# A change to a kernel

A Trainium2 kernel in Tile for eight cores. Each change is traced through the code before it is run; then its result is given, and at the end why.

## The inputs

From the reference program:

~~~python
D_MODEL = 2048
BATCH = 1
SEQ = 1024
DEPTH = 1
N_META = 16
D_ATTN = D_MODEL // 2
D_LRU = D_MODEL // 2
N_HEADS = 8
HEAD_DIM = D_ATTN // (2 * N_HEADS)
V_DIM = 2 * HEAD_DIM
N_LRU_BLOCKS = 8
LRU_BLOCK = D_LRU // N_LRU_BLOCKS
CONV_WIDTH = 4
LRU_C = 8.0
N_BUCKETS = 32
MAX_DISTANCE = 128
Q_BLOCK = 128
NORM_EPS = 1e-6
SUBLN_EPS = 1e-5
D_IN = 4 * D_ATTN + 2 * D_LRU
NEG_INF = -1e30
kernel_name = "hymba_diffattn_rglru_block"
_first_inputs = setup_float32
_narrow_inputs = setup_float32
~~~

The reference program's inputs, by name, type and shape, before any split over the cores:

~~~text
x: bfloat16 [1, 1024, 2048]
meta_tokens: bfloat16 [16, 2048]
rel_bias: bfloat16 [32, 8]
norm_g: bfloat16 [1, 2048]
w_in: bfloat16 [1, 2048, 6144]
conv_w: bfloat16 [1, 4, 1024]
conv_b: bfloat16 [1, 1024]
w_a: bfloat16 [1, 8, 128, 128]
b_a: bfloat16 [1, 1024]
w_x: bfloat16 [1, 8, 128, 128]
b_x: bfloat16 [1, 1024]
lru_lambda: bfloat16 [1, 1024]
lam_q1: bfloat16 [1, 64]
lam_k1: bfloat16 [1, 64]
lam_q2: bfloat16 [1, 64]
lam_k2: bfloat16 [1, 64]
subln_g: bfloat16 [1, 128]
w_out: bfloat16 [1, 2048, 2048]
final_g: bfloat16 [2048]
~~~

## The kernel

This version passes the check below.

~~~python
import math
import numpy as np
from concourse import mybir
import concourse.bass as bass
from concourse.masks import make_identity
BF = mybir.dt.bfloat16
F32 = mybir.dt.float32
ACT = mybir.ActivationFunctionType
ALU = mybir.AluOpType
AX = mybir.AxisListType
G = [list(range(8))]
W8 = ("core_a", "core_b", "hbm")
D = 2048
KT = 16
NM = 16
NT = 8
def input_shard_spec():
    return {
        "rel_bias": (None, W8),
        "conv_w": (None, None, W8),
        "conv_b": (None, W8),
        "b_a": (None, W8),
        "b_x": (None, W8),
        "lru_lambda": (None, W8),
        "w_a": (None, W8, None, None),
        "w_x": (None, W8, None, None),
        "w_out": (None, None, W8),
        "final_g": (W8,),
    }
def buckets():
    d = np.arange(128)
    big = 16 + (np.log(np.maximum(d, 1).astype(np.float32) / np.float32(16)) / np.float32(math.log(8.0)) * np.float32(16)).astype(np.int32)
    return np.where(d < 16, d, np.minimum(big, 31))
def kernel(tc, ins, outs):
    nc = tc.nc
    out = outs[0]
    x = ins["x"][0]
    pid = nc.sync.partition_id()
    from contextlib import ExitStack
    es = ExitStack()
    with es:
        cst = es.enter_context(tc.sbuf_pool(name="cst", bufs=1))
        wk = es.enter_context(tc.sbuf_pool(name="wk", bufs=2))
        ps = es.enter_context(tc.psum_pool(name="ps", bufs=4))
        att_all = [cst.tile([128, 8, 128], BF, name=f"att_all{j}") for j in range(NT)]
        CH = [(0, 2), (2, 5), (5, 8)]
        rec_all = [cst.tile([128, 8, (b - a) * 128], BF, name=f"rec_all{i}") for i, (a, b) in enumerate(CH)]
        z_all = [cst.tile([128, 8, 129], F32, name=f"z_all{j}") for j in range(NT)]
        cc = es.enter_context(tc.collective(replica_groups=G, shared_outs=[t[:] for t in att_all + rec_all + z_all], sems=19))
        sems = list(cc.sems)
        def allgather(dst, src):
            s = sems.pop()
            inc = cc.remote_dma_broadcast_einops(dst[:], src, remote_sem=s, repeat="R p f -> S p R f")
            cc.wait_inc(s, inc, acquire=[dst[:]])
        ident = cst.tile([128, 128], BF, name="ident")
        make_identity(nc, ident[:])
        identf = cst.tile([128, 128], F32, name="identf")
        make_identity(nc, identf[:])
        anti = cst.tile([128, 128], BF, name="anti")
        nc.gpsimd.memset(anti[:], 0.0)
        nc.gpsimd.affine_select(out=anti[:], in_=anti[:], compare_op=ALU.not_equal, fill=1.0, base=-127,
                                pattern=[[1, 128]], channel_multiplier=1)
        ones = cst.tile([128, 128], F32, name="ones")
        nc.vector.memset(ones[:], 1.0)
        mhalf = cst.tile([128, 1], F32, name="mhalf")
        nc.vector.memset(mhalf[:], -0.5)
        xts = {}
        def load_x(j):
            t = wk.tile([128, D], BF, name="xt", bufs=4)
            nc.sync.dma_start(out=t[:], in_=x[j * 128:(j + 1) * 128, :])
            xts[j] = t
        wt = cst.tile([128, KT, 6, 128], BF, name="wt")
        wv = ins["w_in"][0].rearrange("(k p) (s c) -> p k s c", p=128, s=6)
        def load_w(s):
            nc.sync.dma_start(out=wt[:, :, s, :], in_=wv[:, :, s, bass.ds(pid * 128, 128)])
        pr = cst.tile([25, 128], BF, name="pr")
        xm = cst.tile([NM, D], BF, name="xm")
        lams = cst.tile([128, 4, 64], BF, name="lams")
        rb_row = cst.tile([1, 32], BF, name="rb_row")
        wa = cst.tile([128, 2, 128], BF, name="wa")
        load_x(0)
        nc.scalar.dma_start(out=pr[0:16, :], in_=ins["norm_g"][0].rearrange("(k p) -> k p", p=128))
        nc.scalar.dma_start(out=xm[:], in_=ins["meta_tokens"][:, :])
        nc.sync.dma_start(out=rb_row[:], in_=ins["rel_bias"][:, :].rearrange("a b -> b a"))
        nc.sync.dma_start(out=pr[16:20, :], in_=ins["conv_w"][0])
        for i, n in enumerate(["conv_b", "b_a", "b_x", "lru_lambda", "subln_g"]):
            (nc.scalar if i < 3 else nc.sync).dma_start(out=pr[20 + i:21 + i, :], in_=ins[n][:, :])
        load_w(4)
        load_x(1)
        load_w(5)
        for i, n in enumerate(["lam_q1", "lam_k1", "lam_q2", "lam_k2"]):
            nc.gpsimd.dma_start(out=lams[:, i, :], in_=ins[n][0].partition_broadcast(128))
        nc.gpsimd.dma_start(out=wa[:, 0, :], in_=ins["w_a"][0, 0])
        nc.gpsimd.dma_start(out=wa[:, 1, :], in_=ins["w_x"][0, 0])
        load_w(1)
        load_w(0)
        load_x(2)
        load_w(2)
        load_w(3)
        load_x(3)
        prg = ps.tile([128, 16], BF, name="bk")
        nc.tensor.transpose(prg[:], pr[0:16, :], ident[0:16, 0:16])
        gcol = cst.tile([128, KT], F32, name="gcol")
        nc.vector.tensor_copy(gcol[:], prg[:])
        prp = ps.tile([128, 25], BF, name="bk")
        nc.tensor.transpose(prp[:], pr[:], ident[0:25, 0:25])
        prm = cst.tile([128, 25], F32, name="prm")
        nc.vector.tensor_copy(prm[:], prp[:])
        cw = [prm[:, 16 + i:17 + i] for i in range(4)]
        cb = prm[:, 20:21]
        hb = cst.tile([128, 2], F32, name="hb")
        nc.vector.tensor_scalar(hb[:], prm[:, 21:23], 0.5, None, ALU.mult)
        hba, hbx = hb[:, 0:1], hb[:, 1:2]
        gsub = cst.tile([128, 1], F32, name="gsub")
        nc.vector.tensor_scalar(gsub[:], prm[:, 24:25], 0.4, None, ALU.mult)
        sp = cst.tile([128, 4], F32, name="sp")
        nl = prm[:, 23:24]
        nc.vector.scalar_tensor_tensor(sp[:, 0:1], nl, -1.0, nl, ALU.mult, ALU.max)
        nc.scalar.activation(sp[:, 1:2], sp[:, 0:1], ACT.Exp, scale=-1.0)
        nc.scalar.activation(sp[:, 2:3], sp[:, 1:2], ACT.Ln, bias=1.0)
        nc.vector.tensor_scalar(sp[:, 3:4], nl, -1.0, 0.0, ALU.mult, ALU.max)
        sp4 = cst.tile([128, 2], F32, name="sp4")
        nc.vector.scalar_tensor_tensor(sp4[:, 0:1], sp[:, 2:3], 1.0, sp[:, 3:4], ALU.mult, ALU.add)
        nc.vector.tensor_scalar(sp4[:, 1:2], sp4[:, 0:1], -4.0, None, ALU.mult)
        nc.vector.tensor_scalar(sp4[:, 0:1], sp4[:, 0:1], 4.0, None, ALU.mult)
        p4, m4 = sp4[:, 0:1], sp4[:, 1:2]
        lt = cst.tile([128, 2, 64], F32, name="lt")
        ls = cst.tile([128, 4], F32, name="ls")
        nlam = cst.tile([128, 1], F32, name="nlam")
        for i in range(2):
            nc.vector.tensor_tensor(lt[:, i, :], lams[:, 2 * i, :], lams[:, 2 * i + 1, :], ALU.mult)
        nc.vector.reduce_sum(ls[:, 0:2], lt[:], axis=AX.X)
        nc.scalar.activation(ls[:, 2:4], ls[:, 0:2], ACT.Exp)
        nc.vector.scalar_tensor_tensor(nlam[:], ls[:, 3:4], -0.2, ls[:, 2:3], ALU.add, ALU.subtract)
        rb = cst.tile([1, 32], F32, name="rb")
        nc.gpsimd.tensor_copy(rb[:], rb_row[:])
        nc.gpsimd.tensor_scalar(rb[:], rb[:], rb[:, 31:32], None, ALU.subtract)
        rtab = cst.tile([1, 367], BF, name="rtab")
        nc.gpsimd.memset(rtab[:], 0.0)
        nc.gpsimd.memset(rtab[:, 240:367], -1e30)
        bk = buckets()
        for b in range(31):
            ds_ = np.nonzero(bk == b)[0]
            lo, hi = 239 - int(ds_[-1]), 240 - int(ds_[0])
            nc.gpsimd.tensor_copy(rtab[:, lo:hi], rb[:, b:b + 1].to_broadcast([1, hi - lo]))
        rdram = nc.dram_tensor("rdram", [1, 367], BF)
        nc.gpsimd.dma_start(out=rdram[:, :], in_=rtab[:])
        bwin = cst.tile([128, 240], BF, name="bwin")
        rsrc = rdram[:, :]
        nc.gpsimd.dma_start(out=bwin[:], in_=bass.AP(rsrc.tensor, rsrc.offset, [[1, 128], [1, 240]]))
        def fold_g(s, ns=1):
            for k in range(KT):
                w_ = wt[:, k, s:s + ns, :]
                nc.vector.tensor_scalar(w_, w_, gcol[:, k:k + 1], None, ALU.mult)
        hT = cst.tile([128, KT, 1040], BF, name="hT")
        rs = cst.tile([128, NT + 1, 4], F32, name="rs")
        RB = cst.tile([128, 1040], F32, name="RB")
        junk = cst.tile([128, D // 2], BF, name="junk")
        def norm(src, n, col, i, eng):
            tp = ps.tile([128, KT, 128], BF, name="s", bufs=2)
            for k in range(KT):
                nc.tensor.transpose(tp[:, k, 0:n], src[0:n, k * 128:(k + 1) * 128], ident[0:n, 0:n])
            nc.scalar.copy(hT[:, 0:6, col:col + n], tp[:, 0:6, 0:n])
            nc.vector.tensor_copy(hT[:, 6:16, col:col + n], tp[:, 6:16, 0:n])
            ss, r = rs[0:n, i, 0:1], rs[0:n, i, 1:2]
            for q in range(2):
                sc, acc = src[0:n, q * 1024:(q + 1) * 1024], rs[0:n, i, 2 + q:3 + q]
                if eng == 0:
                    nc.scalar.activation(junk[0:n, :], sc, ACT.Square, accum_out=acc)
                else:
                    nc.vector.tensor_tensor_reduce(junk[0:n, :], sc, sc, 1.0, 0.0, ALU.mult, ALU.add, acc)
            nc.vector.tensor_tensor(ss, rs[0:n, i, 2:3], rs[0:n, i, 3:4], ALU.add)
            nc.vector.tensor_scalar(ss, ss, 1.0 / D, 1e-6, ALU.mult, ALU.add)
            nc.gpsimd.tensor_tensor(r, ss, mhalf[0:n, :], ALU.pow)
            nc.vector.tensor_scalar(rs[0:n, i, 2:3], r, 0.5, None, ALU.mult)
            dg = wk.tile([128, 128], F32, name="dg")
            nc.vector.tensor_scalar(dg[0:n, 0:n], identf[0:n, 0:n], r, None, ALU.mult)
            bp = ps.tile([128, n], F32, name="bk")
            nc.tensor.matmul(bp[:], lhsT=ones[0:n, :], rhs=dg[0:n, 0:n], start=True, stop=True)
            nc.scalar.copy(RB[:, col:col + n], bp[:])
        kT = cst.tile([128, 1040], BF, name="kT")
        qT = cst.tile([128, 1024], BF, name="qT")
        V = cst.tile([128, NT, 128], BF, name="V")
        Vm = cst.tile([NM, 128], BF, name="Vm")
        SG = cst.tile([128, NT, 128], BF, name="SG")
        uT = cst.tile([128, 3 + 1040], BF, name="uT")
        nc.vector.memset(uT[:, 0:3], 0.0)
        def proj_T(s, c0, n):
            p = ps.tile([128, n], F32, name="bk")
            for k in range(KT):
                nc.tensor.matmul(p[:], lhsT=wt[:, k, s, :], rhs=hT[:, k, c0:c0 + n], start=k == 0, stop=k == KT - 1)
            return p
        def proj_vg(j):
            p = ps.tile([128, 256], F32, name="bk")
            for k in range(KT):
                nc.tensor.matmul(p[:], lhsT=hT[:, k, NM + j * 128:NM + (j + 1) * 128], rhs=wt[:, k, 2:4, :], start=k == 0, stop=k == KT - 1)
            nc.vector.tensor_scalar(V[:, j, :], p[:, 0:128], rs[:, j, 1:2], None, ALU.mult)
            tg = wk.tile([128, 128], F32, name="tg")
            nc.scalar.activation(tg[:], p[:, 128:256], ACT.Tanh, scale=rs[:, j, 2:3])
            nc.vector.scalar_tensor_tensor(SG[:, j, :], tg[:], 1.0, p[:, 128:256], ALU.add, ALU.mult)
        def proj_vmeta():
            p = ps.tile([NM, 128], F32, name="bk")
            for k in range(KT):
                nc.tensor.matmul(p[:], lhsT=hT[:, k, 0:NM], rhs=wt[:, k, 2, :], start=k == 0, stop=k == KT - 1)
            nc.vector.tensor_scalar(Vm[:], p[:], rs[0:NM, NT, 1:2], None, ALU.mult)
        hprev = [None]
        def lru(ci, a0, b0, gl):
            s0 = 0 if ci == 0 else NM + a0 * 128
            s1 = NM + b0 * 128
            n = s1 - s0
            nr = (b0 - a0) * 128
            off = n - nr
            cv = wk.tile([128, 400], F32, name="cv", bufs=1)[:, 0:n]
            cvb = wk.tile([128, 400], BF, name="cvb")[:, 0:n]
            nc.scalar.activation(cv, uT[:, s0:s0 + n], ACT.Identity, scale=cw[0], bias=cb)
            nc.vector.scalar_tensor_tensor(cv, uT[:, s0 + 1:s0 + 1 + n], cw[1], cv, ALU.mult, ALU.add)
            nc.vector.scalar_tensor_tensor(cv, uT[:, s0 + 2:s0 + 2 + n], cw[2], cv, ALU.mult, ALU.add)
            nc.vector.scalar_tensor_tensor(cvb, uT[:, s0 + 3:s0 + 3 + n], cw[3], cv, ALU.mult, ALU.add)
            pa = ps.tile([128, n], F32, name="bk")
            nc.tensor.matmul(pa[:], lhsT=wa[:, 0, :], rhs=cvb, start=True, stop=True)
            px = ps.tile([128, n], F32, name="bk")
            nc.tensor.matmul(px[:], lhsT=wa[:, 1, :], rhs=cvb, start=True, stop=True)
            ta = wk.tile([128, 400], F32, name="ta", bufs=1)[:, 0:n]
            ti = wk.tile([128, 400], F32, name="ti", bufs=1)[:, 0:n]
            nc.scalar.activation(ta, pa[:], ACT.Tanh, scale=0.5, bias=hba)
            nc.scalar.activation(ti, px[:], ACT.Tanh, scale=0.5, bias=hbx)
            a = wk.tile([128, 400], F32, name="a", bufs=1)[:, 0:n]
            nc.scalar.activation(a, ta, ACT.Exp, scale=m4, bias=m4)
            nc.scalar.activation(ta, ta, ACT.Tanh, scale=p4, bias=p4)
            a2 = wk.tile([128, 400], F32, name="cv", bufs=1)[:, 0:n]
            nc.scalar.activation(a2, a, ACT.Square)
            nc.vector.scalar_tensor_tensor(a2, a2, 1.0, ta, ALU.add, ALU.mult)
            nc.scalar.activation(a2, a2, ACT.Sqrt)
            if ci == 0:
                nc.gpsimd.memset(a2[:, 0:1], 1.0)
            nc.vector.scalar_tensor_tensor(ti, ti, 1.0, cvb, ALU.add, ALU.mult)
            nc.vector.scalar_tensor_tensor(ti, ti, 0.5, a2, ALU.mult, ALU.mult)
            h = wk.tile([128, 400], F32, name="hs", bufs=1)[:, 0:n]
            nc.vector.tensor_tensor_scan(h, a, ti, 0.0 if hprev[0] is None else hprev[0], ALU.mult, ALU.add)
            hl = wk.tile([128, 1], F32, name="hl")
            nc.vector.tensor_copy(hl[:], h[:, n - 1:n])
            hprev[0] = hl[:]
            tg = wk.tile([128, 400], BF, name="tgl", bufs=1)[:, 0:nr]
            nc.scalar.activation(tg, gl, ACT.Tanh, scale=0.5)
            nc.vector.scalar_tensor_tensor(tg, tg, 1.0, gl, ALU.add, ALU.mult)
            rc = wk.tile([128, 384], BF, name="rc")[:, 0:nr]
            nc.vector.scalar_tensor_tensor(rc, h[:, off:n], 0.5, tg, ALU.mult, ALU.mult)
            allgather(rec_all[ci], rc)
        def attention(j):
            L = 128 * (j + 1)
            N = L + NM
            split = N > 1024
            S, X = [], []
            for m in range(2):
                S.append(ps.tile([128, 1024], F32, name="s", bufs=2))
                X.append(ps.tile([128, NM], F32, name="bk") if split else None)
            segs = [([S[0][:, c:min(c + 512, N)], S[1][:, c:min(c + 512, N)]], c, min(512, N - c)) for c in range(0, min(N, 1024), 512)]
            if split:
                segs.append(([X[0][:], X[1][:]], 1024, NM))
            wc = max(0, 128 * j - 96)
            win = [(wc, N - wc, 240 - (N - wc))]
            for dst, c, w in segs:
                for m in range(2):
                    pr_ = slice(64 * m, 64 * m + 64)
                    hit = any(max(c, wc) < min(c + w, wc + ww) for wc, ww, _ in win)
                    nc.tensor.matmul(dst[m], lhsT=qT[pr_, j * 128:(j + 1) * 128], rhs=kT[pr_, c:c + w], start=True, stop=not hit)
            for wc, ww, b0 in win:
                for dst, c, w in segs:
                    lo, hi = max(c, wc), min(c + w, wc + ww)
                    if lo >= hi:
                        continue
                    for m in range(2):
                        nc.tensor.matmul(dst[m][:, lo - c:hi - c], lhsT=anti[:], rhs=bwin[:, b0 + lo - wc:b0 + hi - wc],
                                         start=False, stop=True)
            M = min(N, 1024)
            st = wk.tile([128, 16], F32, name="ast")
            E = []
            for m in range(2):
                nm = st[:, m:m + 1]
                nc.vector.reduce_max(nm, S[m][:, 0:M], axis=AX.X, negate=True)
                if split:
                    nc.vector.reduce_max(st[:, 4 + m:5 + m], X[m][:], axis=AX.X, negate=True)
                    nc.vector.tensor_tensor(nm, nm, st[:, 4 + m:5 + m], ALU.min)
                e = wk.tile([128, 1040], BF, name=f"e{m}")
                nc.scalar.activation(e[:, 0:M], S[m][:, 0:M], ACT.Exp, bias=nm, accum_out=st[:, 2 + m:3 + m])
                if split:
                    nc.scalar.activation(e[:, M:N], X[m][:], ACT.Exp, bias=nm, accum_out=st[:, 6 + m:7 + m])
                    nc.vector.tensor_tensor(st[:, 2 + m:3 + m], st[:, 2 + m:3 + m], st[:, 6 + m:7 + m], ALU.add)
                E.append(e)
            l1, l2 = st[:, 2:3], st[:, 3:4]
            nc.vector.reciprocal(st[:, 8:9], l2)
            nc.vector.scalar_tensor_tensor(st[:, 9:10], l1, nlam[:], st[:, 8:9], ALU.mult, ALU.mult)
            nc.vector.scalar_tensor_tensor(st[:, 10:11], l1, 1e-5, l1, ALU.mult, ALU.mult)
            P = E[0]
            nc.vector.tensor_scalar(E[1][:, 0:N], E[1][:, 0:N], st[:, 9:10], None, ALU.mult)
            nc.vector.tensor_tensor(P[:, 0:N], E[1][:, 0:N], E[0][:, 0:N], ALU.add)
            PT = wk.tile([128, NT, 128], BF, name="PT")
            PTm = wk.tile([NM, 128], BF, name="PTm")
            b = 0
            while b <= j:
                nb = min(4, j + 1 - b)
                tp = ps.tile([128, 4, 128], BF, name="bk")
                for i in range(nb):
                    nc.tensor.transpose(tp[:, i, :], P[:, NM + (b + i) * 128:NM + (b + i + 1) * 128], ident[:])
                if b == 0:
                    nc.scalar.copy(PT[:, b:b + nb, :], tp[:, 0:nb, :])
                else:
                    nc.vector.tensor_copy(PT[:, b:b + nb, :], tp[:, 0:nb, :])
                b += nb
            tp = ps.tile([NM, 128], BF, name="bk")
            nc.tensor.transpose(tp[:], P[:, 0:NM], ident[:])
            nc.vector.tensor_copy(PTm[:], tp[:])
            O = ps.tile([128, 128], F32, name="bk")
            for b in range(j + 1):
                nc.tensor.matmul(O[:], lhsT=PT[:, b, :], rhs=V[:, b, :], start=b == 0, stop=False)
            nc.tensor.matmul(O[:], lhsT=PTm[:], rhs=Vm[:], start=False, stop=True)
            sq = wk.tile([128, 128], F32, name="sq")
            nc.scalar.activation(sq[:], O[:], ACT.Square, accum_out=st[:, 11:12])
            nc.vector.scalar_tensor_tensor(st[:, 12:13], st[:, 11:12], 1.0 / 128, st[:, 10:11], ALU.mult, ALU.add)
            nc.gpsimd.tensor_tensor(st[:, 14:15], st[:, 12:13], mhalf[:], ALU.pow)
            nc.vector.tensor_tensor(st[:, 13:14], st[:, 14:15], rs[:, j, 1:2], ALU.mult)
            an = wk.tile([128, 128], BF, name="an")
            nc.vector.scalar_tensor_tensor(an[:], O[:], st[:, 13:14], SG[:, j, :], ALU.mult, ALU.mult)
            tp = ps.tile([128, 128], BF, name="bk")
            nc.tensor.transpose(tp[:], an[:], ident[:])
            at = wk.tile([128, 128], BF, name="at")
            nc.vector.tensor_scalar(at[:], tp[:], gsub[:], None, ALU.mult)
            allgather(att_all[j], at[:])
        wo = cst.tile([128, KT, 256], BF, name="wo")
        xs = cst.tile([128, NT, 256], BF, name="xs")
        fg = cst.tile([128, 256], BF, name="fg")
        def load_out():
            nc.sync.dma_start(out=wo[:], in_=ins["w_out"][0].rearrange("(k p) c -> p k c", p=128))
            nc.sync.dma_start(out=xs[:], in_=x.rearrange("(t p) d -> p t d", p=128)[:, :, bass.ds(pid * 256, 256)])
            nc.sync.dma_start(out=fg[:], in_=ins["final_g"][:].partition_broadcast(128))
        def outproj(j):
            ci = [i for i, (a, b) in enumerate(CH) if a <= j < b][0]
            o = (j - CH[ci][0]) * 128
            p = ps.tile([128, 256], F32, name="bk")
            for r in range(8):
                nc.tensor.matmul(p[:], lhsT=rec_all[ci][:, r, o:o + 128], rhs=wo[:, 8 + r, :], start=r == 0, stop=False)
            for r in range(8):
                nc.tensor.matmul(p[:], lhsT=att_all[j][:, r, :], rhs=wo[:, r, :], start=False, stop=r == 7)
            y = wk.tile([128, 256], F32, name="y")
            nc.vector.tensor_tensor(y[:], p[:], xs[:, j, :], ALU.add)
            z = wk.tile([128, 129], F32, name="z")
            sq = wk.tile([128, 256], BF, name="ysq", bufs=1)
            nc.scalar.activation(sq[:], y[:], ACT.Square, accum_out=z[:, 128:129])
            nc.vector.tensor_tensor(z[:, 0:128].bitcast(BF), y[:], fg[:], ALU.mult)
            allgather(z_all[j], z[:])
        def final(j):
            st = wk.tile([128, 2], F32, name="fst")
            zf = z_all[j][:]
            nc.vector.reduce_sum(st[:, 0:1], zf[:, :, 128], axis=AX.X)
            nc.vector.tensor_scalar(st[:, 0:1], st[:, 0:1], 1.0 / D, 1e-6, ALU.mult, ALU.add)
            nc.gpsimd.tensor_tensor(st[:, 1:2], st[:, 0:1], mhalf[:], ALU.pow)
            zz = z_all[j][:].bitcast(BF)[:, :, 0:256]
            nc.vector.tensor_scalar(zz, zz, st[:, 1:2], None, ALU.mult)
            nc.sync.dma_start(out=out[0, j * 128:(j + 1) * 128, :].rearrange("p (r c) -> p r c", r=8), in_=zz)
        norm(xts[0], 128, NM, 0, 0)
        norm(xm, NM, 0, NT, 0)
        fold_g(4)
        for ci, (a, b) in enumerate(CH):
            n = (b - a) * 128
            c0 = NM + a * 128
            p0 = 0 if ci == 0 else c0
            p1 = NM + b * 128
            for j in range(max(a, 1), b):
                if j not in xts:
                    load_x(j)
                norm(xts[j], 128, NM + j * 128, j, 0)
            u = proj_T(4, p0, p1 - p0)
            nc.vector.tensor_tensor(uT[:, 3 + p0:3 + p1], u[:], RB[:, p0:p1], ALU.mult)
            if ci == 0:
                fold_g(5)
            gp = proj_T(5, c0, n)
            gl = wk.tile([128, 384], BF, name="gl", bufs=1)[:, 0:n]
            nc.vector.tensor_tensor(gl, gp[:], RB[:, c0:p1], ALU.mult)
            lru(ci, a, b, gl)
            if ci == 0:
                fold_g(0, 2)
            k = proj_T(1, p0, p1 - p0)
            nc.vector.tensor_tensor(kT[:, p0:p1], k[:], RB[:, p0:p1], ALU.mult)
            q = proj_T(0, c0, n)
            nc.vector.scalar_tensor_tensor(qT[:, a * 128:b * 128], q[:], 0.125, RB[:, c0:p1], ALU.mult, ALU.mult)
            if ci == 0:
                fold_g(2, 2)
                proj_vmeta()
            for j in range(a, b):
                proj_vg(j)
                attention(j)
            if ci == 0:
                load_x(4)
                load_out()
            for j in range(a, b):
                outproj(j)
                final(j)
~~~

## The check

Each version is built for the chip and then run in the instruction-level simulator with its race detector on. The run must end, and the outputs must be finite and agree with the reference within bounds. A version can fail by a data race, a semaphore race, a deadlock, NaN or inf, wrong values, a read of memory that it has not written, or a refusal by the build. The simulator fills memory that was never written with NaN and refuses most reads of bytes that still belong to an earlier tile. Tile gives a tile its slot at its first write; tiles of one tag take their slots in the order in which the code first writes them, while other ready work may be reordered; a deadlock over slots is found when the kernel is built.

## Change 1, to the kernel above

~~~diff
--- before.py
+++ after.py
@@ -35,7 +35,6 @@
     nc = tc.nc
     out = outs[0]
     x = ins["x"][0]
-    pid = nc.sync.partition_id()
     from contextlib import ExitStack
     es = ExitStack()
     with es:
@@ -52,6 +51,7 @@
             s = sems.pop()
             inc = cc.remote_dma_broadcast_einops(dst[:], src, remote_sem=s, repeat="R p f -> S p R f")
             cc.wait_inc(s, inc, acquire=[dst[:]])
+        es.enter_context(tc.manual_schedule(engines={mybir.EngineType.PE, mybir.EngineType.SP}))
         ident = cst.tile([128, 128], BF, name="ident")
         make_identity(nc, ident[:])
         identf = cst.tile([128, 128], F32, name="identf")
@@ -66,109 +66,70 @@
         nc.vector.memset(mhalf[:], -0.5)
         xts = {}
         def load_x(j):
-            t = wk.tile([128, D], BF, name="xt", bufs=4)
+            t = wk.tile([128, D], BF, name="xt", bufs=5)
             nc.sync.dma_start(out=t[:], in_=x[j * 128:(j + 1) * 128, :])
             xts[j] = t
         wt = cst.tile([128, KT, 6, 128], BF, name="wt")
         wv = ins["w_in"][0].rearrange("(k p) (s c) -> p k s c", p=128, s=6)
         def load_w(s):
             nc.sync.dma_start(out=wt[:, :, s, :], in_=wv[:, :, s, bass.ds(pid * 128, 128)])
-        pr = cst.tile([25, 128], BF, name="pr")
-        xm = cst.tile([NM, D], BF, name="xm")
+        pr = cst.tile([24, 128], BF, name="pr")
+        xm = wk.tile([128, D], BF, name="xt", bufs=5)
         lams = cst.tile([128, 4, 64], BF, name="lams")
         rb_row = cst.tile([1, 32], BF, name="rb_row")
         wa = cst.tile([128, 2, 128], BF, name="wa")
+        nc.scalar.dma_start(out=xm[0:NM, :], in_=ins["meta_tokens"][:, :])
+        nc.scalar.dma_start(out=pr[0:16, :], in_=ins["norm_g"][0].rearrange("(k p) -> k p", p=128))
+        nc.scalar.dma_start(out=rb_row[:], in_=ins["rel_bias"][:, :].rearrange("a b -> b a"))
         load_x(0)
-        nc.scalar.dma_start(out=pr[0:16, :], in_=ins["norm_g"][0].rearrange("(k p) -> k p", p=128))
-        nc.scalar.dma_start(out=xm[:], in_=ins["meta_tokens"][:, :])
-        nc.sync.dma_start(out=rb_row[:], in_=ins["rel_bias"][:, :].rearrange("a b -> b a"))
-        nc.sync.dma_start(out=pr[16:20, :], in_=ins["conv_w"][0])
-        for i, n in enumerate(["conv_b", "b_a", "b_x", "lru_lambda", "subln_g"]):
-            (nc.scalar if i < 3 else nc.sync).dma_start(out=pr[20 + i:21 + i, :], in_=ins[n][:, :])
+        load_x(1)
+        pid = nc.sync.partition_id()
         load_w(4)
-        load_x(1)
+        load_w(1)
+        load_x(2)
+        load_w(0)
+        load_x(3)
+        load_x(4)
         load_w(5)
-        for i, n in enumerate(["lam_q1", "lam_k1", "lam_q2", "lam_k2"]):
-            nc.gpsimd.dma_start(out=lams[:, i, :], in_=ins[n][0].partition_broadcast(128))
+        load_w(2)
+        load_w(3)
+        nc.gpsimd.dma_start(out=pr[16:20, :], in_=ins["conv_w"][0])
+        for i, n in enumerate(["conv_b", "b_a", "b_x", "lru_lambda"]):
+            nc.gpsimd.dma_start(out=pr[20 + i:21 + i, :], in_=ins[n][:, :])
         nc.gpsimd.dma_start(out=wa[:, 0, :], in_=ins["w_a"][0, 0])
         nc.gpsimd.dma_start(out=wa[:, 1, :], in_=ins["w_x"][0, 0])
-        load_w(1)
-        load_w(0)
-        load_x(2)
-        load_w(2)
-        load_w(3)
-        load_x(3)
+        sg_row = cst.tile([1, 128], BF, name="sg_row")
+        nc.sync.dma_start(out=sg_row[:], in_=ins["subln_g"][:, :])
+        for i, n in enumerate(["lam_q1", "lam_k1", "lam_q2", "lam_k2"]):
+            nc.sync.dma_start(out=lams[:, i, :], in_=ins[n][0].partition_broadcast(128))
         prg = ps.tile([128, 16], BF, name="bk")
         nc.tensor.transpose(prg[:], pr[0:16, :], ident[0:16, 0:16])
         gcol = cst.tile([128, KT], F32, name="gcol")
         nc.vector.tensor_copy(gcol[:], prg[:])
-        prp = ps.tile([128, 25], BF, name="bk")
-        nc.tensor.transpose(prp[:], pr[:], ident[0:25, 0:25])
-        prm = cst.tile([128, 25], F32, name="prm")
-        nc.vector.tensor_copy(prm[:], prp[:])
-        cw = [prm[:, 16 + i:17 + i] for i in range(4)]
-        cb = prm[:, 20:21]
-        hb = cst.tile([128, 2], F32, name="hb")
-        nc.vector.tensor_scalar(hb[:], prm[:, 21:23], 0.5, None, ALU.mult)
-        hba, hbx = hb[:, 0:1], hb[:, 1:2]
-        gsub = cst.tile([128, 1], F32, name="gsub")
-        nc.vector.tensor_scalar(gsub[:], prm[:, 24:25], 0.4, None, ALU.mult)
-        sp = cst.tile([128, 4], F32, name="sp")
-        nl = prm[:, 23:24]
-        nc.vector.scalar_tensor_tensor(sp[:, 0:1], nl, -1.0, nl, ALU.mult, ALU.max)
-        nc.scalar.activation(sp[:, 1:2], sp[:, 0:1], ACT.Exp, scale=-1.0)
-        nc.scalar.activation(sp[:, 2:3], sp[:, 1:2], ACT.Ln, bias=1.0)
-        nc.vector.tensor_scalar(sp[:, 3:4], nl, -1.0, 0.0, ALU.mult, ALU.max)
-        sp4 = cst.tile([128, 2], F32, name="sp4")
-        nc.vector.scalar_tensor_tensor(sp4[:, 0:1], sp[:, 2:3], 1.0, sp[:, 3:4], ALU.mult, ALU.add)
-        nc.vector.tensor_scalar(sp4[:, 1:2], sp4[:, 0:1], -4.0, None, ALU.mult)
-        nc.vector.tensor_scalar(sp4[:, 0:1], sp4[:, 0:1], 4.0, None, ALU.mult)
-        p4, m4 = sp4[:, 0:1], sp4[:, 1:2]
-        lt = cst.tile([128, 2, 64], F32, name="lt")
-        ls = cst.tile([128, 4], F32, name="ls")
-        nlam = cst.tile([128, 1], F32, name="nlam")
-        for i in range(2):
-            nc.vector.tensor_tensor(lt[:, i, :], lams[:, 2 * i, :], lams[:, 2 * i + 1, :], ALU.mult)
-        nc.vector.reduce_sum(ls[:, 0:2], lt[:], axis=AX.X)
-        nc.scalar.activation(ls[:, 2:4], ls[:, 0:2], ACT.Exp)
-        nc.vector.scalar_tensor_tensor(nlam[:], ls[:, 3:4], -0.2, ls[:, 2:3], ALU.add, ALU.subtract)
-        rb = cst.tile([1, 32], F32, name="rb")
-        nc.gpsimd.tensor_copy(rb[:], rb_row[:])
-        nc.gpsimd.tensor_scalar(rb[:], rb[:], rb[:, 31:32], None, ALU.subtract)
-        rtab = cst.tile([1, 367], BF, name="rtab")
-        nc.gpsimd.memset(rtab[:], 0.0)
-        nc.gpsimd.memset(rtab[:, 240:367], -1e30)
-        bk = buckets()
-        for b in range(31):
-            ds_ = np.nonzero(bk == b)[0]
-            lo, hi = 239 - int(ds_[-1]), 240 - int(ds_[0])
-            nc.gpsimd.tensor_copy(rtab[:, lo:hi], rb[:, b:b + 1].to_broadcast([1, hi - lo]))
-        rdram = nc.dram_tensor("rdram", [1, 367], BF)
-        nc.gpsimd.dma_start(out=rdram[:, :], in_=rtab[:])
-        bwin = cst.tile([128, 240], BF, name="bwin")
-        rsrc = rdram[:, :]
-        nc.gpsimd.dma_start(out=bwin[:], in_=bass.AP(rsrc.tensor, rsrc.offset, [[1, 128], [1, 240]]))
-        def fold_g(s, ns=1):
+        def fold_g(s, ns=1, eng=None):
             for k in range(KT):
                 w_ = wt[:, k, s:s + ns, :]
-                nc.vector.tensor_scalar(w_, w_, gcol[:, k:k + 1], None, ALU.mult)
+                (eng or nc.vector).tensor_scalar(w_, w_, gcol[:, k:k + 1], None, ALU.mult)
         hT = cst.tile([128, KT, 1040], BF, name="hT")
         rs = cst.tile([128, NT + 1, 4], F32, name="rs")
         RB = cst.tile([128, 1040], F32, name="RB")
         junk = cst.tile([128, D // 2], BF, name="junk")
-        def norm(src, n, col, i, eng):
-            tp = ps.tile([128, KT, 128], BF, name="s", bufs=2)
-            for k in range(KT):
-                nc.tensor.transpose(tp[:, k, 0:n], src[0:n, k * 128:(k + 1) * 128], ident[0:n, 0:n])
-            nc.scalar.copy(hT[:, 0:6, col:col + n], tp[:, 0:6, 0:n])
-            nc.vector.tensor_copy(hT[:, 6:16, col:col + n], tp[:, 6:16, 0:n])
+        def transp(src, n, col, early):
+            for g in range(2):
+                tp = ps.tile([128, 8, 128], BF, name="bk") if not early else ps.tile([128, 16, 128], BF, name="s", bufs=2)
+                for i in range(8):
+                    k = g * 8 + i
+                    nc.tensor.transpose(tp[:, i, 0:n], src[0:n, k * 128:(k + 1) * 128], ident[0:n, 0:n])
+                dst = hT[:, g * 8:(g + 1) * 8, col:col + n]
+                if g == 0:
+                    nc.scalar.copy(dst, tp[:, 0:8, 0:n])
+                else:
+                    nc.vector.tensor_copy(dst, tp[:, 0:8, 0:n])
+        def stats(src, n, i, col):
             ss, r = rs[0:n, i, 0:1], rs[0:n, i, 1:2]
             for q in range(2):
                 sc, acc = src[0:n, q * 1024:(q + 1) * 1024], rs[0:n, i, 2 + q:3 + q]
-                if eng == 0:
-                    nc.scalar.activation(junk[0:n, :], sc, ACT.Square, accum_out=acc)
-                else:
-                    nc.vector.tensor_tensor_reduce(junk[0:n, :], sc, sc, 1.0, 0.0, ALU.mult, ALU.add, acc)
+                nc.scalar.activation(junk[0:n, :], sc, ACT.Square, accum_out=acc)
             nc.vector.tensor_tensor(ss, rs[0:n, i, 2:3], rs[0:n, i, 3:4], ALU.add)
             nc.vector.tensor_scalar(ss, ss, 1.0 / D, 1e-6, ALU.mult, ALU.add)
             nc.gpsimd.tensor_tensor(r, ss, mhalf[0:n, :], ALU.pow)
@@ -185,11 +146,13 @@
         SG = cst.tile([128, NT, 128], BF, name="SG")
         uT = cst.tile([128, 3 + 1040], BF, name="uT")
         nc.vector.memset(uT[:, 0:3], 0.0)
-        def proj_T(s, c0, n):
+        def proj_T(s, c0, n, evac):
             p = ps.tile([128, n], F32, name="bk")
             for k in range(KT):
                 nc.tensor.matmul(p[:], lhsT=wt[:, k, s, :], rhs=hT[:, k, c0:c0 + n], start=k == 0, stop=k == KT - 1)
-            return p
+                if k == 7:
+                    yield
+            evac(p)
         def proj_vg(j):
             p = ps.tile([128, 256], F32, name="bk")
             for k in range(KT):
@@ -204,18 +167,19 @@
                 nc.tensor.matmul(p[:], lhsT=hT[:, k, 0:NM], rhs=wt[:, k, 2, :], start=k == 0, stop=k == KT - 1)
             nc.vector.tensor_scalar(Vm[:], p[:], rs[0:NM, NT, 1:2], None, ALU.mult)
         hprev = [None]
-        def lru(ci, a0, b0, gl):
+        hs, gls = {}, {}
+        def lru_a(ci):
+            a0, b0 = CH[ci]
             s0 = 0 if ci == 0 else NM + a0 * 128
             s1 = NM + b0 * 128
             n = s1 - s0
-            nr = (b0 - a0) * 128
-            off = n - nr
             cv = wk.tile([128, 400], F32, name="cv", bufs=1)[:, 0:n]
             cvb = wk.tile([128, 400], BF, name="cvb")[:, 0:n]
             nc.scalar.activation(cv, uT[:, s0:s0 + n], ACT.Identity, scale=cw[0], bias=cb)
             nc.vector.scalar_tensor_tensor(cv, uT[:, s0 + 1:s0 + 1 + n], cw[1], cv, ALU.mult, ALU.add)
             nc.vector.scalar_tensor_tensor(cv, uT[:, s0 + 2:s0 + 2 + n], cw[2], cv, ALU.mult, ALU.add)
             nc.vector.scalar_tensor_tensor(cvb, uT[:, s0 + 3:s0 + 3 + n], cw[3], cv, ALU.mult, ALU.add)
+            yield 2
             pa = ps.tile([128, n], F32, name="bk")
             nc.tensor.matmul(pa[:], lhsT=wa[:, 0, :], rhs=cvb, start=True, stop=True)
             px = ps.tile([128, n], F32, name="bk")
@@ -240,11 +204,17 @@
             hl = wk.tile([128, 1], F32, name="hl")
             nc.vector.tensor_copy(hl[:], h[:, n - 1:n])
             hprev[0] = hl[:]
+            hs[ci] = h
+        def lru_b(ci):
+            a0, b0 = CH[ci]
+            nr = (b0 - a0) * 128
+            h, gl = hs[ci], gls[ci]
+            off = h.shape[1] - nr
             tg = wk.tile([128, 400], BF, name="tgl", bufs=1)[:, 0:nr]
             nc.scalar.activation(tg, gl, ACT.Tanh, scale=0.5)
             nc.vector.scalar_tensor_tensor(tg, tg, 1.0, gl, ALU.add, ALU.mult)
             rc = wk.tile([128, 384], BF, name="rc")[:, 0:nr]
-            nc.vector.scalar_tensor_tensor(rc, h[:, off:n], 0.5, tg, ALU.mult, ALU.mult)
+            nc.vector.scalar_tensor_tensor(rc, h[:, off:off + nr], 0.5, tg, ALU.mult, ALU.mult)
             allgather(rec_all[ci], rc)
         def attention(j):
             L = 128 * (j + 1)
@@ -294,6 +264,7 @@
             P = E[0]
             nc.vector.tensor_scalar(E[1][:, 0:N], E[1][:, 0:N], st[:, 9:10], None, ALU.mult)
             nc.vector.tensor_tensor(P[:, 0:N], E[1][:, 0:N], E[0][:, 0:N], ALU.add)
+            yield 3 if j < 4 else 4
             PT = wk.tile([128, NT, 128], BF, name="PT")
             PTm = wk.tile([NM, 128], BF, name="PTm")
             b = 0
@@ -310,6 +281,7 @@
             tp = ps.tile([NM, 128], BF, name="bk")
             nc.tensor.transpose(tp[:], P[:, 0:NM], ident[:])
             nc.vector.tensor_copy(PTm[:], tp[:])
+            yield 1
             O = ps.tile([128, 128], F32, name="bk")
             for b in range(j + 1):
                 nc.tensor.matmul(O[:], lhsT=PT[:, b, :], rhs=V[:, b, :], start=b == 0, stop=False)
@@ -321,6 +293,7 @@
             nc.vector.tensor_tensor(st[:, 13:14], st[:, 14:15], rs[:, j, 1:2], ALU.mult)
             an = wk.tile([128, 128], BF, name="an")
             nc.vector.scalar_tensor_tensor(an[:], O[:], st[:, 13:14], SG[:, j, :], ALU.mult, ALU.mult)
+            yield 2
             tp = ps.tile([128, 128], BF, name="bk")
             nc.tensor.transpose(tp[:], an[:], ident[:])
             at = wk.tile([128, 128], BF, name="at")
@@ -357,41 +330,176 @@
             zz = z_all[j][:].bitcast(BF)[:, :, 0:256]
             nc.vector.tensor_scalar(zz, zz, st[:, 1:2], None, ALU.mult)
             nc.sync.dma_start(out=out[0, j * 128:(j + 1) * 128, :].rearrange("p (r c) -> p r c", r=8), in_=zz)
-        norm(xts[0], 128, NM, 0, 0)
-        norm(xm, NM, 0, NT, 0)
+        rb = cst.tile([1, 32], F32, name="rb")
+        nc.gpsimd.tensor_copy(rb[:], rb_row[:])
+        nc.gpsimd.tensor_scalar(rb[:], rb[:], rb[:, 31:32], None, ALU.subtract)
+        rtab = cst.tile([1, 367], BF, name="rtab")
+        nc.gpsimd.memset(rtab[:], 0.0)
+        nc.gpsimd.memset(rtab[:, 240:367], -1e30)
+        bk = buckets()
+        for bi in range(31):
+            ds_ = np.nonzero(bk == bi)[0]
+            lo, hi = 239 - int(ds_[-1]), 240 - int(ds_[0])
+            nc.gpsimd.tensor_copy(rtab[:, lo:hi], rb[:, bi:bi + 1].to_broadcast([1, hi - lo]))
+        bwin = cst.tile([128, 240], BF, name="bwin")
+        rsrc = rtab[:]
+        nc.gpsimd.dma_start(out=bwin[:], in_=bass.AP(rsrc.tensor, rsrc.offset, [[rsrc.ap[0][0], 1], [1, 128], [1, 240]]))
+        secs = []
+        def tick():
+            for e in list(secs):
+                e[1] -= 1
+                if e[1] <= 0:
+                    try:
+                        e[1] = next(e[0]) or 1
+                    except StopIteration:
+                        secs.remove(e)
+        def begin(gen, key):
+            secs.append([gen, 0, key])
+        def need(key):
+            while any(e[2] == key for e in secs):
+                tick()
+        def unit(gen):
+            for _ in gen:
+                tick()
+            tick()
+        def cols(ci, meta):
+            a, b = CH[ci]
+            return (0 if ci == 0 and meta else NM + a * 128), NM + b * 128
+        def X(j):
+            if j not in xts:
+                load_x(j)
+            transp(xts[j], 128, NM + j * 128, j < 3)
+            tick()
+        def ST(j):
+            stats(xts[j], 128, j, NM + j * 128)
+        def U(ci):
+            p0, p1 = cols(ci, True)
+            unit(proj_T(4, p0, p1 - p0, lambda p: nc.vector.tensor_tensor(uT[:, 3 + p0:3 + p1], p[:], RB[:, p0:p1], ALU.mult)))
+            begin(lru_a(ci), ('l', ci))
+        def GL(ci):
+            c0, c1 = cols(ci, False)
+            gl = wk.tile([128, 384], BF, name="gl", bufs=1)[:, 0:c1 - c0]
+            gls[ci] = gl
+            unit(proj_T(5, c0, c1 - c0, lambda p: nc.vector.tensor_tensor(gl, p[:], RB[:, c0:c1], ALU.mult)))
+        def K(ci):
+            p0, p1 = cols(ci, True)
+            unit(proj_T(1, p0, p1 - p0, lambda p: nc.vector.tensor_tensor(kT[:, p0:p1], p[:], RB[:, p0:p1], ALU.mult)))
+        def Q(ci):
+            c0, c1 = cols(ci, False)
+            unit(proj_T(0, c0, c1 - c0, lambda p: nc.vector.scalar_tensor_tensor(
+                qT[:, c0 - NM:c1 - NM], p[:], 0.125, RB[:, c0:c1], ALU.mult, ALU.mult)))
+        def VG(j):
+            proj_vg(j)
+            tick()
+        def A(j):
+            begin(attention(j), ('a', j))
+        def OP(j):
+            need(('a', j))
+            outproj(j)
+            tick()
+        transp(xm, NM, 0, True)
+        stats(xm, NM, NT, 0)
+        X(0)
+        X(1)
+        ST(0)
         fold_g(4)
-        for ci, (a, b) in enumerate(CH):
-            n = (b - a) * 128
-            c0 = NM + a * 128
-            p0 = 0 if ci == 0 else c0
-            p1 = NM + b * 128
-            for j in range(max(a, 1), b):
-                if j not in xts:
-                    load_x(j)
-                norm(xts[j], 128, NM + j * 128, j, 0)
-            u = proj_T(4, p0, p1 - p0)
-            nc.vector.tensor_tensor(uT[:, 3 + p0:3 + p1], u[:], RB[:, p0:p1], ALU.mult)
-            if ci == 0:
-                fold_g(5)
-            gp = proj_T(5, c0, n)
-            gl = wk.tile([128, 384], BF, name="gl", bufs=1)[:, 0:n]
-            nc.vector.tensor_tensor(gl, gp[:], RB[:, c0:p1], ALU.mult)
-            lru(ci, a, b, gl)
-            if ci == 0:
-                fold_g(0, 2)
-            k = proj_T(1, p0, p1 - p0)
-            nc.vector.tensor_tensor(kT[:, p0:p1], k[:], RB[:, p0:p1], ALU.mult)
-            q = proj_T(0, c0, n)
-            nc.vector.scalar_tensor_tensor(qT[:, a * 128:b * 128], q[:], 0.125, RB[:, c0:p1], ALU.mult, ALU.mult)
-            if ci == 0:
-                fold_g(2, 2)
-                proj_vmeta()
-            for j in range(a, b):
-                proj_vg(j)
-                attention(j)
-            if ci == 0:
-                load_x(4)
-                load_out()
-            for j in range(a, b):
-                outproj(j)
-                final(j)
+        prp = ps.tile([128, 24], BF, name="bk")
+        nc.tensor.transpose(prp[:], pr[:], ident[0:24, 0:24])
+        prm = cst.tile([128, 24], F32, name="prm")
+        nc.vector.tensor_copy(prm[:], prp[:])
+        cw = [prm[:, 16 + i:17 + i] for i in range(4)]
+        cb = prm[:, 20:21]
+        hb = cst.tile([128, 2], F32, name="hb")
+        nc.vector.tensor_scalar(hb[:], prm[:, 21:23], 0.5, None, ALU.mult)
+        hba, hbx = hb[:, 0:1], hb[:, 1:2]
+        sp = cst.tile([128, 4], F32, name="sp")
+        nl = prm[:, 23:24]
+        nc.vector.scalar_tensor_tensor(sp[:, 0:1], nl, -1.0, nl, ALU.mult, ALU.max)
+        nc.scalar.activation(sp[:, 1:2], sp[:, 0:1], ACT.Exp, scale=-1.0)
+        nc.scalar.activation(sp[:, 2:3], sp[:, 1:2], ACT.Ln, bias=1.0)
+        nc.vector.tensor_scalar(sp[:, 3:4], nl, -1.0, 0.0, ALU.mult, ALU.max)
+        sp4 = cst.tile([128, 2], F32, name="sp4")
+        nc.vector.scalar_tensor_tensor(sp4[:, 0:1], sp[:, 2:3], 1.0, sp[:, 3:4], ALU.mult, ALU.add)
+        nc.vector.tensor_scalar(sp4[:, 1:2], sp4[:, 0:1], -4.0, None, ALU.mult)
+        nc.vector.tensor_scalar(sp4[:, 0:1], sp4[:, 0:1], 4.0, None, ALU.mult)
+        p4, m4 = sp4[:, 0:1], sp4[:, 1:2]
+        ST(1)
+        U(0)
+        fold_g(0, 2)
+        K(0)
+        X(2)
+        Q(0)
+        ST(2)
+        X(3)
+        X(4)
+        ST(3)
+        ST(4)
+        U(1)
+        fold_g(5)
+        K(1)
+        GL(0)
+        need(('l', 0))
+        lru_b(0)
+        sgp = ps.tile([128, 1], BF, name="bk")
+        nc.tensor.transpose(sgp[:], sg_row[:], ident[0:1, 0:1])
+        gsub = cst.tile([128, 1], F32, name="gsub")
+        nc.vector.tensor_scalar(gsub[:], sgp[:], 0.4, None, ALU.mult)
+        lt = wk.tile([128, 2, 64], F32, name="cv", bufs=1)
+        ls = cst.tile([128, 4], F32, name="ls")
+        nlam = cst.tile([128, 1], F32, name="nlam")
+        for i in range(2):
+            nc.vector.tensor_tensor(lt[:, i, :], lams[:, 2 * i, :], lams[:, 2 * i + 1, :], ALU.mult)
+        nc.vector.reduce_sum(ls[:, 0:2], lt[:], axis=AX.X)
+        nc.scalar.activation(ls[:, 2:4], ls[:, 0:2], ACT.Exp)
+        nc.vector.scalar_tensor_tensor(nlam[:], ls[:, 3:4], -0.2, ls[:, 2:3], ALU.add, ALU.subtract)
+        fold_g(2, 2)
+        Q(1)
+        proj_vmeta()
+        VG(0)
+        A(0)
+        VG(1)
+        load_x(5)
+        load_x(6)
+        load_x(7)
+        load_out()
+        GL(1)
+        need(('l', 1))
+        lru_b(1)
+        A(1)
+        VG(2)
+        VG(3)
+        A(2)
+        X(5)
+        ST(5)
+        VG(4)
+        X(6)
+        ST(6)
+        A(3)
+        X(7)
+        ST(7)
+        K(2)
+        Q(2)
+        A(4)
+        U(2)
+        OP(0)
+        OP(1)
+        A(5)
+        GL(2)
+        need(('l', 2))
+        lru_b(2)
+        final(0)
+        final(1)
+        VG(5)
+        A(6)
+        VG(6)
+        OP(2)
+        VG(7)
+        A(7)
+        final(2)
+        for j in range(3, 8):
+            OP(j)
+            if j > 3:
+                final(j - 1)
+        while secs:
+            tick()
+        final(7)
~~~

### Trace

1. Hunks, in order.
- `pid` moves from the top to just before `load_w(4)`.
- `manual_schedule` fixes the order of PE and SP.
- Tag `xt` goes from 4 to 5 slots and `xm` becomes one of its tiles.
- `pr` shrinks to 24 rows, `sg_row` is new, and the DMAs change queues and order.
- `norm` splits into `transp` (tags `s` or `bk`) and `stats`.
- `proj_T`, `lru_a` and `attention` become generators. `lru_b` is separate.
- `lt` moves to tag `cv`.
- `bwin` loads from SBUF `rtab`; `rdram` is gone.
- A hand-ordered driver with `tick`, `need` and `unit` replaces the loop.

2. Names and parameter rows. `load_w` reads `pid` only when called, and the first call follows `pid = nc.sync.partition_id()`. `pr` receives 0:16 from norm_g, 16:20 from conv_w and 20..23 from four vectors, so all 24 rows are written before `transpose(prp[:], pr[:], ident[0:24, 0:24])`. Column 23 is `lru_lambda`, as `nl` expects. The gain now comes from `sg_row` transposed to `sgp` [128,1], times 0.4. The odd count pairs its last slot with zero (the Trainium skill's PSUM page), which harms nothing: only column 0 is read. `cw`, `hba`, `p4` and `gsub` are bound before any generator that uses them is advanced.

3. `bwin`. The source is `[[rsrc.ap[0][0], 1], [1, 128], [1, 240]]` on a one-partition tile. Does it leave the row? The largest element is 127+239 = 366 of 367. Later steps run along the partition, which is wanted here: row p receives rtab[p:p+240], the same window as through DRAM. A DMA source may repeat elements. The destination names each element once. The source shape has an extra leading 1; both sides hold 128×240 elements. How the builder treats that leading 1 is not printed.

4. `xt` slots. First writes are xm, x0, x1, x2, x3, filling five. `load_x(4)` waits on SP, in order, for xm. The readers of xm are `transp(xm...)` and the Squares in `stats`; they need `ident` and the scalar DMA, nothing later on SP. PE has only the `prg` transpose ahead, which waits for a scalar DMA. `load_w(5)` behind x4 is first used in `GL(0)`, after X(4). x5, x6, x7 take the slots of x0, x1, x2, all read before. Rows 16:128 of xm are unwritten, but every read is `src[0:n]` with n=16. No cycle here. Space: five `xt` tiles equal the old four plus `xm`; `sg_row` is small and `lt` leaves `cst`.

5. PSUM. `bk` [128,8,128] bf16 is 2048 B, one bank, times 4. `s` is 4096 B, two banks, times 2. Total eight. A `proj_T` of n=384 fp32 uses 1536 B. Its group stays open across `yield`, yet the interleaved matmuls use other tiles, hence other banks, so no `first_mm` clears its bits.

6. LRU ticks. `U(0)` begins l0. `K(0)`'s first tick runs stage 1 (counter 2), the second makes 1, and `X(2)` makes 0: stage 2 runs and `hs[0]` is set. `U(1)` begins l1; `K(1)` runs stage 1 and leaves counter 1. The mid tick of `GL(0)` runs stage 2 of l1.

7. That puts h(1)'s scan, tag `hs` with bufs=1, in the code before `lru_b(0)` reads h(0). Does this lock? h(1) waits for the release of h(0), after `rc` in `lru_b(0)`. That needs `gl`, needing PE's second half of `GL(0)`. PE first runs pa(1), px(1), which need `cvb` and `bk` slots; pa and px are drained by Tanh into `ta`, `ti`, whose previous tiles ended with l0. None of it needs h(1). Vector is not in `engines={PE, SP}`, so `lru_b(0)` may run before the waiting scan. The remaining candidate is `lt` on `cv`: it follows a2(1), which is released by the `ti` product, before the scan. The chain ends. Reading h(0) is safe because the slot changes only at h(1)'s first write.

8. Later: `lru_b(1)` precedes `U(2)`, so h(2) is free. `gl` of GL(1) follows `lru_b(0)`.

9. Attention ticks from A(0): VG(1) t1, GL(1) t2-3, VG(2) t4, VG(3) t5, X(5) t6, VG(4) t7, X(6) t8, X(7) t9, K(2) t10-11, Q(2) t12-13, U(2) t14-15, OP(0) t16, OP(1) t17, GL(2) t18-19, VG(5) t20, VG(6) t21, OP(2) t22, VG(7) t23, OP(3) t24, OP(4) t25.
Stage 1 (scores): a0 t1, a1 t4, a2 t6, a3 t9, a4 t14, a5 t18, a6 t21, a7 t24.
Stage 2 (transposes): t4, t7, t9, t12, t18, t22, t25 for a0..a6.
Stage 3 (O): t5, t8, t10, t13, t19, t23 for a0..a5.

10. Could in-order PE lock over `e0`, `ast` or `s`? S(j+1) needs exp(j), which needs e(j-2) transposed and st(j-2) released in stage 3 of j-2. S of a3 at t9 needs a0 stage 3 at t5. S of a5 at t18 needs a2 at t10. S of a7 at t24 needs a4 at t19. Stage 2 of a6 at t25 also needs a4 at t19. Every need lies earlier on PE. `PT` and `an` have two slots, and their predecessors two back are finished (an(0) is transposed at t7, an(2) written after t10). Only a7 is split; its two `X` tiles drain through Vector and Scalar.

11. Data before use in code. A(5) begins before VG(5), which is the suspicious one: its O reads `V[:, 5, :]` at t23, while VG(5) emits at t20. a6's O comes after t25, after VG(6) at t21; VG(7) precedes A(7). K(0) covers columns 0:272 for j≤1, K(1) to 656 for j≤4, and K(2) precedes A(4) and A(5). U(1) follows ST(2..4); K(2) follows ST(5..7). `fold_g(5)` precedes GL(0), `fold_g(2, 2)` precedes `proj_vmeta` and VG(0), and `fold_g(0, 2)` precedes K(0).

12. Collectives. 3+8+8 = 19 gathers match `sems=19`, each with its own semaphore and destination written once. `OP(j)` calls `need(('a', j))`; OP(2) follows `lru_b(1)`, OP(5) follows `lru_b(2)`. Each `final(j)` follows its `outproj(j)`. Which engine issues the remote DMA is not printed; at any code position its source needs only earlier PE and SP work.

13. Weighing. No fault is found. The riskiest access is h(0)'s read in `lru_b(0)` behind h(1) in code; it is closed by `engines={mybir.EngineType.PE, mybir.EngineType.SP}`, which leaves Vector free to reorder. The next risk is the builder's treatment of the `bwin` pattern. The forecast is a pass.

Verdict before the run: it passes the check (chance of passing: 77 in 100).

### Result

The version passed the check.

## Why change 1 passed

A near version read memory that it had not written, or went out of bounds:

~~~text
concourse.bass_interp.WorkerFailure: Worker process crashed during simulation: 1 (exit code 1), 2 (exit code 1), 4 (exit code 1), 5 (exit code 1), 6 (exit code 1), 7 (exit code 1), 8 (exit code 1)
Worker 1 raised RuntimeError: Attempt to read data for sbuf tensor att_all6_109 (id: 12) accessed memory that's uninitialized
(The other workers' errors are in this exception's `raised`, and on stderr.)
~~~

From that version to this one:

~~~diff
--- before.py
+++ after.py
@@ -354,6 +354,9 @@
                     except StopIteration:
                         secs.remove(e)
-        def begin(gen):
-            secs.append([gen, 0])
+        def begin(gen, key):
+            secs.append([gen, 0, key])
+        def need(key):
+            while any(e[2] == key for e in secs):
+                tick()
         def unit(gen):
             for _ in gen:
@@ -373,5 +376,5 @@
             p0, p1 = cols(ci, True)
             unit(proj_T(4, p0, p1 - p0, lambda p: nc.vector.tensor_tensor(uT[:, 3 + p0:3 + p1], p[:], RB[:, p0:p1], ALU.mult)))
-            begin(lru_a(ci))
+            begin(lru_a(ci), ('l', ci))
         def GL(ci):
             c0, c1 = cols(ci, False)
@@ -390,6 +393,7 @@
             tick()
         def A(j):
-            begin(attention(j))
+            begin(attention(j), ('a', j))
         def OP(j):
+            need(('a', j))
             outproj(j)
             tick()
@@ -435,4 +439,5 @@
         K(1)
         GL(0)
+        need(('l', 0))
         lru_b(0)
         sgp = ps.tile([128, 1], BF, name="bk")
@@ -459,4 +464,5 @@
         load_out()
         GL(1)
+        need(('l', 1))
         lru_b(1)
         A(1)
@@ -480,4 +486,5 @@
         A(5)
         GL(2)
+        need(('l', 2))
         lru_b(2)
         final(0)
~~~

The easiest place to break is the tail of the driver, where `OP(j)` runs while `attention(j)` is still a generator in `secs`. Only the generator's last part calls `allgather(att_all[j], at[:])`, and `cc.wait_inc(..., acquire=[dst[:]])` orders this core's later accesses of that buffer, not earlier ones. An `outproj` emitted earlier gets no wait.

Counted from A(0) with the printed yields, a6's parts fall on t21, t25, t26 and t28; a7's on t24, t28, t29 and t31. OP(5) makes t26. Without `need(('a', j))`, `outproj(6)` comes next, before the gather at t28, and reads `att_all[6]` in its second matmul loop.

That is the near version's message: `att_all6_109` "accessed memory that's uninitialized". OP(0) to OP(5) are safe there by tick count, since a5 ends at t25. `outproj(7)` would also have come too early (not run).

In the passing version, `need(('a', 6))` forces t27 and t28 before `outproj(6)`, and `need(('a', 7))` forces t30 and t31. The kernel before the change called `attention(j)` whole before `outproj(j)`.

The deciding rule is that `cc.wait_inc` makes this core's later accesses of the acquired buffer wait, not earlier ones, together with the tick code. By the same count every `need(('l', ci))` finds its generator already ended, so only the call in `OP(j)` changes what is emitted.

On a chip. No chip run of this version is shown, and a pass in the simulator leaves that open.

The trace in hindsight. The forecast was right. Step 12 decided it: "`OP(j)` calls `need(('a', j))`". It did not work out that the call does anything: the tables in step 9 stop at t25, before a6's gather at t28, and step 13 ranked h(0)'s read as riskiest instead.

Step 4, "first used in `GL(0)`", is false: `fold_g(5)` uses those weights before K(1), still after X(4). Step 12, "destination written once", is false for `z_all[j]`, which `final(j)` scales in place.

The remaining tick counts recount correctly. Step 3 left the leading 1 of the `bwin` pattern open and step 7 rested on Vector reordering; the pass settles both for the build and simulator only.

To carry over. When straight-line code becomes generators advanced by ticks, count the ticks through the last unit and check that each gather is emitted before the read of its buffer, because `cc.wait_inc` orders only later accesses.
